# A change to a kernel

A Trainium2 kernel in raw Bass. Each change is traced through the code before it is run; then its result is given, and at the end why.

## The inputs

From the reference program:

~~~python
D_MODEL = 1024
BATCH = 1
SEQ = 1024
DEPTH = 1
CHUNK = 64
PLE_DIM = 256
D_CONV = D_MODEL
CONV_WIDTH = 31
D_POOL = D_MODEL
N_POOL_GROUPS = 4
POOL_GROUP = D_POOL // N_POOL_GROUPS
POOL_WINDOWS = (2, 4, 8, 16)
N_BRANCHES = 2
D_IN = 2 * D_CONV + D_POOL + N_BRANCHES * D_MODEL
N_EXPERTS = 64
TOP_K = 8
N_GROUPS = 8
TOPK_GROUPS = 4
D_EXPERT = 256
D_SHARED = 256
ROUTED_SCALE = 2.5
MOE_BLOCK = 128
NORM_EPS = 1e-6
kernel_name = 'hybrid_conv_pool_moe_block'
_drawn_inputs = setup_inputs
def setup_inputs(seed: int = 0) -> dict:
    key = jax.random.key(seed)
    ks = iter(jax.random.split(key, 40))
    L, D = DEPTH, D_MODEL
    def nrm(shape, scale):
        return jax.random.normal(next(ks), shape, jnp.float32) * scale
    def gain(shape):
        return 1.0 + nrm(shape, 0.05)
    return {
        'x': nrm((BATCH, SEQ, D), 1.0),
        'p': nrm((DEPTH, BATCH, SEQ, PLE_DIM), 1.0),
        'g_mix': gain((L, D)),
        'w_in': nrm((L, D, D_IN), D ** -0.5),
        'b_in': nrm((L, D_IN), 0.02),
        'w_dw': nrm((L, CONV_WIDTH, D_CONV), CONV_WIDTH ** -0.5),
        'b_dw': nrm((L, D_CONV), 0.02),
        'g_cln': gain((L, D_CONV)),
        'b_cln': nrm((L, D_CONV), 0.02),
        'w_conv_out': nrm((L, D_CONV, D), D_CONV ** -0.5),
        'b_conv_out': nrm((L, D), 0.02),
        'w_pool': nrm((L, N_POOL_GROUPS, POOL_GROUP, POOL_GROUP), POOL_GROUP ** -0.5),
        's_pool': 1.0 + nrm((L, D_POOL), 0.1),
        'w_out': nrm((L, D, D), D ** -0.5),
        'g_ffn': gain((L, D)),
        'w_router': nrm((L, D, N_EXPERTS), D ** -0.5),
        'b_router': nrm((L, N_EXPERTS), 0.01),
        'w_e_gate': nrm((L, N_EXPERTS, D, D_EXPERT), D ** -0.5),
        'w_e_up': nrm((L, N_EXPERTS, D, D_EXPERT), D ** -0.5),
        'w_e_down': nrm((L, N_EXPERTS, D_EXPERT, D), D_EXPERT ** -0.5),
        'w_s_gate': nrm((L, D, D_SHARED), D ** -0.5),
        'w_s_up': nrm((L, D, D_SHARED), D ** -0.5),
        'w_s_down': nrm((L, D_SHARED, D), D_SHARED ** -0.5),
        'g_ple': gain((L, D)),
        'w_ple_gate': nrm((L, D, D), D ** -0.5),
        'w_ple': nrm((L, PLE_DIM, D), PLE_DIM ** -0.5),
        'g_final': gain((D,)),
    }
def setup_inputs(seed=0):
    import zlib
    import numpy as np
    out = dict(_drawn_inputs(seed))
    spreads = {}
    factors = {'g_ple': 8.0}
    for name, (base, spread) in spreads.items():
        noise = np.random.default_rng([zlib.crc32(name.encode()), seed]).standard_normal(out[name].shape)
        drawn = base * np.exp(spread * noise) if base else spread * noise
        out[name] = __import__('jax').numpy.asarray(drawn.astype(out[name].dtype))
    for name, factor in factors.items():
        out[name] = (out[name] * factor).astype(out[name].dtype)
    return out
~~~

## The kernel

This version passes the check below. Parts that the changes do not touch are left out, as marked.

~~~python
import concourse.bass as bass
from concourse import mybir
from contextlib import ExitStack
import math
F32 = mybir.dt.float32
F32R = mybir.dt.float32r
I32 = mybir.dt.int32
U32 = mybir.dt.uint32
ALU = mybir.AluOpType
ACT = mybir.ActivationFunctionType
AX = mybir.AxisListType
P = 128
D = 1024
S = 1024
KC = D // P
HALF = 512
NH = S // HALF
# ... lines 18 to 20 left out
WINDOWS = (2, 4, 8, 16)
# ... lines 22 to 29 left out
E, GROUPS, TOP_GROUPS, TOP_K, FF = 64, 8, 4, 8, 256
# ... lines 31 to 33 left out
EX = E + 3
NT = S // P
TE, TK = NT * E, NT * TOP_K
LESS = 64
# ... lines 38 to 42 left out
def wait_at(eng, sem, value, gate):
    eng.wait_ge(sem, value)
    eng.sem_inc(gate, 1)
# ... lines 46 to 50 left out
    def at(self, name, offset, shape, dtype):
        size = 4 * math.prod(shape[1:])
        assert offset % 32 == 0 and offset + size <= self.top, (name, offset + size, self.top)
        t = self.nc.alloc_sbuf_tensor_at(name, shape, dtype, offset=self.base + offset)
        return t.ap() if hasattr(t, "ap") and callable(t.ap) else t[:]
KB = 1024
CONST = 0
RUN = 3840
# ... lines 59 to 73 left out
def dense_chunk(nc, ks, wh, wl, x_hi, x_lo, out, before=None):
    for i, k in enumerate(ks):
        if before:
            before(i)
        cols = slice(i * P, (i + 1) * P)
        for h in range(NH):
            t = slice(h * HALF, (h + 1) * HALF)
# ... lines 81 to 85 left out
def build(nc, i, out):
# ... lines 87 to 89 left out
    off = [CONST]
# ... lines 91 to 101 left out
    wcount = const("wcount", len(WINDOWS) * UPAD).rearrange("p (g t) -> p g t", g=len(WINDOWS))
    upper = const("upper", P)
# ... lines 104 to 110 stand in the diff
    w_hi = m.at("w_hi", W_HI, [P, 2, D], F32R)
    w_lo = m.at("w_lo", W_LO, [P, 2, D], F32R)
    gates = [ctx.enter_context(nc.semaphore(f"past_wait_{n}")) for n in ("sp", "pe", "pool", "act", "dve")]
    banks = [ctx.enter_context(nc.psum_tensor(f"bank{b}", [P, 2, HALF], F32)) for b in range(4)]
# ... lines 115 to 125 left out
    def split_weights(pool, n):
# ... lines 127 to 132 left out
        nc.gpsimd.tensor_tensor(w_lo[:, s], raw[:, s], w_hi[:, s], ALU.subtract).then_inc(w_split, 1)
# ... lines 134 to 141 left out
    with ExitStack() as c:
        sem = lambda n: first_sems.new(f"first_{n}")
# ... lines 144 to 159 left out
        def _(sp):
# ... lines 161 to 173 left out
        def _(pool):
# ... lines 175 to 189 left out
        def _(act):
# ... lines 191 to 204 left out
            for k in range(KC):
                act.wait_ge(scaled, k + 1)
                nc.scalar.copy(x_hi[:, k, :], ht[:, k % 2]).then_inc(rounded, 1)
# ... lines 208 to 212 left out
        def _(pe):
# ... lines 214 to 229 left out
            for n in range(1, FIRST):
                pe.wait_ge(w_split, n + 1)
                if n == 3:
                    pe.wait_ge(rooted, NH)
                dense_chunk(nc, range(KC), w_hi[:, n % 2], w_lo[:, n % 2], xu_hi, xu_lo, slots[n]).then_inc(done, 1)
        @block.vector
        def _(dve):
            dve.wait_ge(gains, 16 * len(early_small))
            for k in range(KC):
                dve.wait_ge(raw_rounded, k + 1)
                nc.vector.scalar_tensor_tensor(out=xu_lo[:, k, :], in0=res[:, k, :], scalar=g_mix[:, k:k + 1], in1=xu_hi[:, k, :],
                                               op0=ALU.mult, op1=ALU.subtract).then_inc(raw_low, 1)
# ... lines 242 to 248 left out
            dve.wait_ge(inverse, NH)
# ... lines 250 to 257 left out
            def split(k):
                dve.wait_ge(rounded, k + 1)
                nc.vector.tensor_tensor(x_lo[:, k, :], ht[:, k % 2], x_hi[:, k, :], ALU.subtract).then_inc(low, 1)
# ... lines 261 to 289 left out
    wp_raw = m.at("wp_raw", CONST + 4 * KB, [P, 4 * P], F32)
    wp_hi, wp_lo = m.at("wp_hi", CONST + 6 * KB, [P, 4 * P], F32R), m.at("wp_lo", CONST + 8 * KB, [P, 4 * P], F32R)
# ... lines 292 to 297 left out
    run_sq = m.at("run_sq", CONST + RUN, [P, S], F32)
    wr = m.at("wr", CONST + RUN + 4 * KB, [P, KC, E + 1], F32)
# ... lines 300 to 302 left out
    spare_d = [nc.dram_tensor(f"spare_rows{q}", (S + P, 8), I32).ap() for q in range(3)]
# ... lines 304 to 306 left out
    lane_at, block_at = [CONST + 6 * KB, FREE + 12 * KB, FREE + 92 * KB], [FREE + q * KB for q in (16, 22, 84)]
# ... lines 308 to 311 left out
    beyond_i = m.at("beyond_i", FREE + 22 * KB, [P, TE], I32)
# ... lines 313 to 325 left out
    table = m.at("table", CONST + 5376, [P, COLS], I32)
    score, sel, masked = (m.at(n, CONST + (4 + 2 * j) * KB, [P, TE], F32) for j, n in enumerate(("score", "sel", "masked")))
# ... lines 328 to 332 left out
    before, m1 = small("before", GROUPS * GROUPS), small("m1", E)
    ramp, own = small("ramp", LISTS + 1), small("own", 1)
    m2, dup, g_score, g_keep, g_pen = (small(n, E) for n in ("m2", "dup", "gsc", "keep", "pen"))
    top8, place_i, block_of, lane_of = small("top8", TK), small("place_i", TK, I32), small("block_of", TK), small("lane_of", TK)
    den, token, vacant = small("den", NT), small("token", NT), m.at("vacant", CONST + 6 * KB, [P, LISTS], F32)
    rt8, inv8 = small("rt8", NT), m.at("inv8", FREE + 31 * KB, [P, NT], F32)
    count, blocks_f, cum, slot_f = (small(n, EX) for n in ("count", "blocks", "cum", "slotf"))
    count_i = small("counti", EX, I32)
# ... lines 341 to 344 left out
    UP = 2 * FF * KC
    DOWN = FF // P * D
# ... lines 347 to 349 left out
    XK, FK = X_HI // KB, FREE // KB
# ... lines 351 to 354 left out
    dh = [spot("dn_hi0", XK + 56, DOWN, F32R), spot("dn_hi1", FK + 8, DOWN, F32R)]
    dl = [spot("dn_lo0", XK + 80, DOWN, F32R), spot("dn_lo1", FK + 16, DOWN, F32R)]
# ... lines 357 to 359 left out
    low_sum, g_sum = spot("low_sum", FK + 84, 2 * FF), spot("g_sum", FK + 86, 2 * FF)
    hid, sgm = spot("hid", FK + 72, FF), spot("sgm", FK + 73, FF)
    hth, htl = spot("hth", FK + 74, FF, F32R), spot("htl", FK + 75, FF, F32R)
    y = [spot("y0", FK + 76, D), spot("y1", FK + 88, D), spot("y2", FK + 92, D)]
    o8 = [FREE + 96 * KB]
    def room(name, n, dtype=F32):
# ... lines 366 to 371 stand in the diff
    assert o8[0] <= XG0
# ... lines 373 to 378 stand in the diff
    wg_lo = [spot(f"wg_lo{k}", w_rooms[k], D, F32R) for k in range(KC)]
# ... lines 380 to 391 left out
    g_row = m.at("g_row", CONST + 6 * KB, [P, D], F32)
    sum1, root1, inv1, sum2, root2, inv4 = (m.at(n, CONST + 5184 + 32 * q, [P, NT], F32)
                                            for q, n in enumerate(("sum1", "root1", "inv1", "sum2", "root2", "inv4")))
    G = len(WINDOWS)
    CO, OUT, END, ALL = IN_CHUNKS, IN_CHUNKS + KC, IN_CHUNKS + 2 * KC, IN_CHUNKS + 2 * KC + 4
    at = {kind_ch: n for n, kind_ch in enumerate(IN_ORDER)}
# ... lines 398 to 402 left out
    with ExitStack() as c:
        sem = mix_sem
        normed_last = sem("normed_last")
        read, glu, tap, padded, window = sem("read"), sem("glu"), sem("tap"), sem("padded"), sem("window")
# ... lines 407 to 411 left out
        wp_in, wp_rounded, wp_split = sem("wp_in"), sem("wp_rounded"), sem("wp_split")
# ... lines 413 to 419 left out
        sem = lambda n: sems.new(f"route_{n}")
# ... lines 421 to 433 left out
        sem = lambda n: sems.new(f"expert_{n}")
        gate_kept = sem("gate_kept")
        gu_in = [[sem(f"gu_in{s}_{p}") for p in range(PIECES)] for s in range(2)]
        dn_in = [sem("dn_in0"), sem("dn_in1")]
        gu_rounded, gu_split = sem("gu_rounded"), sem("gu_split")
        dn_rounded, dn_split = sem("dn_rounded"), sem("dn_split")
# ... lines 440 to 443 left out
        h_flipped, h_rounded, h_split, downed, y_read = (
# ... lines 445 to 451 stand in the diff
        acc1_in, acc0_in = [sem("acc1_in0"), sem("acc1_in1")], [sem("acc0_in0"), sem("acc0_in1")]
# ... lines 453 to 458 left out
        halves = [slice(h * HALF, (h + 1) * HALF) for h in range(NH)]
# ... lines 460 to 462 left out
        stored = lambda k: 32 * ROOM[:k].count(ROOM[k])
        lg3 = slots[3].rearrange("p (t e) -> p t e", t=NT)
        def plan_of(eng, e):
            _, values = nc.values_load_multi_w_load_instructions(
                plan[0:1, bass.ds(e, 1), :].rearrange("p a x -> p (a x)"), engines=[eng.engine], min_val=0, max_val=COLS - 2)
            return values
        def further(b, j):
            return nc.s_assert_within(b + j, 0, COLS - 2, skip_runtime_bounds_check_because=(
                "the experts' blocks are at most E + (S * TOP_K - 9 * (LESS + 1)) / LESS together"))
        @block.sync
        def _(sp):
            def load_group(g):
                if g:
                    sp.wait_ge(wp_split, g)
                sp.dma_start(wp_raw[:], i["w_pool"][:, g * 4 * P:(g + 1) * 4 * P]).then_inc(wp_in, 16)
# ... lines 478 to 499 left out
            for n in range(FIRST + 2, ALL):
                load_chunk(sp, n)
                if n == OUT:
                    sp.wait_ge(grouped, KC)
                    sp.dma_start(wr[:, :, 0:E], i["w_router"]).then_inc(wp_in, 16)
# ... lines 505 to 519 left out
            sp.dma_start(sdn_raw.rearrange("p (f n) -> p f n", n=D), i["w_s_down"].rearrange("f p n -> p f n")
                         ).then_inc(wp_in, 16)
# ... lines 522 to 524 left out
            pieces = [slice(p * PIECE, (p + 1) * PIECE) for p in range(PIECES)]
            sp.wait_ge(done, ALL)
            for e in range(2):
                for p, w in enumerate(pieces):
                    sp.dma_start(rg[e][:, w], i["w_gu"][e][:, w]).then_inc(gu_in[e][p], 16)
# ... lines 530 to 536 stand in the diff
            with sp.Fori(1, E // 2) as r:
                for s in range(2):
# ... lines 539 to 542 left out
                    wait_at(sp, dn_split, r * 4 + (2 * s - 2), g)
                    sp.dma_start(rd[1 - s][:], flat_row(i["w_dn"], r * 2 + (s - 1))).then_inc(dn_in[1 - s], 16)
            sp.wait_ge(dn_split, 2 * (E - 1))
# ... lines 546 to 562 left out
                sp.dma_start(out[n * P:(n + 1) * P, cols], out_t[n % 2][:, cols]).then_inc(out_stored[n % 2], 16)
            sp.wait_ge(wg_rounded, 1)
# ... lines 565 to 570 stand in the diff
                if n >= 3:
                    sp.wait_ge(out_made, n - 2)
                    store(n - 3, slice(0, D))
            for n in range(NT - 3, NT - 1):
                sp.wait_ge(out_made, n + 1)
                store(n, slice(0, D))
# ... lines 577 to 585 left out
        def _(pool):
# ... lines 587 to 603 left out
            def average(ch):
# ... lines 605 to 608 left out
                window_step(nc.gpsimd.tensor_tensor(mixed[:, ch], last[:, UPAD:], ub[:, UPAD:], ALU.subtract))
# ... lines 610 to 614 left out
            def split_group(g):
# ... lines 616 to 618 left out
                nc.gpsimd.tensor_tensor(wp_lo[:], wp_raw[:], wp_hi[:], ALU.subtract).then_inc(wp_split, 1)
                for k in range(2):
                    ch = 2 * g + k
                    pool.wait_ge(q_rounded, ch + 1)
                    nc.gpsimd.tensor_tensor(q_lo[:, k], mixed[:, ch], q_hi[:, k], ALU.subtract).then_inc(q_split, 1)
# ... lines 624 to 632 left out
            for n in range(FIRST + 1, END + 2):
# ... lines 634 to 652 left out
                if n == OUT + 1:
                    pool.wait_ge(grouped, KC)
                    nc.gpsimd.memset(wr[:, :, E:E + 1], 0.0)
                    pool.wait_ge(wp_in, 16 * (G + 1))
# ... lines 657 to 681 left out
            nc.gpsimd.memset(xg[0][:], 0.0).then_inc(emptied, 1)
            pool.wait_ge(gs_made, 2)
            pool.wait_ge(chosen, 1)
            nc.gpsimd.memset(xg[1][:], 0.0).then_inc(emptied, 1)
            pool.wait_ge(plan_made, 1)
            second = plan_of(pool, 1)[0]
            g = gates[2]
            def gather(q, b, count_sem, count, rows_read=None):
# ... lines 690 to 693 left out
                wait_at(pool, count_sem, count, g)
                nc.gpsimd.indirect_dma_start(xg[q][:], None, h2_d, bass.IndirectOffsetOnAxis(ap=cur[q][:], axis=0),
                                             bounds_check=S - 1, oob_is_err=False).then_inc(gathered[q], 16)
            def scatter(a, q, b):
                nc.gpsimd.tensor_copy(cur[3 + q][:], table[:, bass.ds(b, 1)]).then_inc(picked_y, 1)
                wait_at(pool, picked_y, b + 1, g)
                wait_at(pool, y_read, b + 2, g)
                nc.gpsimd.indirect_dma_start(acc_d[a], bass.IndirectOffsetOnAxis(ap=cur[3 + q][:], axis=0), y[q][:], None,
                                             bounds_check=S - 1, oob_is_err=False, compute_op=ALU.add).then_inc(scattered[q], 16)
            for q in range(3):
                pool.wait_ge(rows_out[q], 32 * ROOM.count(q))
            pool.wait_ge(gates_out, 16)
            pool.wait_ge(table_made, 1)
            pool.wait_ge(emptied, 2)
            gather(0, 0, picked, 1)
            gather(1, second, picked, 2)
            nc.gpsimd.memset(dh[1][:].bitcast(F32), 0.0).then_inc(emptied, 1)
            nc.gpsimd.memset(dl[1][:].bitcast(F32), 0.0).then_inc(emptied, 1)
            nc.gpsimd.memset(xg[2][:], 0.0).then_inc(emptied, 1)
            pool.wait_ge(emptied, 5)
            with pool.If(plan_of(pool, 0)[1] > 1):
# ... lines 715 to 717 left out
                                             ).then_inc(scattered[q], 16)
            pool.wait_ge(res_out[0], 16)
            pool.wait_ge(res_out[1], 16)
            pool.wait_ge(res_out[2], 16 * (KC - 2))
            pool.wait_ge(sd_read, KC)
            nc.gpsimd.memset(hid[:], 0.0).then_inc(hidden, 1)
            pool.wait_ge(flipped, 1)
            gather(0, plan_of(pool, 2)[0], picked, 3, 1)
# ... lines 726 to 732 stand in the diff
                    with pool.If(more <= 1):
                        with pool.If(next_more > 1):
                            gather(2, further(b, 2), picked_x, behind + 1)
                    wait_at(pool, scattered[s], r * 16 + 16, g)
                    wait_at(pool, scattered[2], behind * 16 + 16, g)
                    scatter(s, s, b)
                    with pool.If(more > 1):
                        with pool.Fori(1, more) as j:
                            bj = further(b, j)
                            with pool.If(j < more - 1):
                                wait_at(pool, gathered[2], (behind + j) * 16, g)
                                gather(2, further(bj, 1), picked_x, behind + j + 1, bj + 2)
                            with pool.If(j >= more - 1):
                                with pool.If(next_more > 1):
                                    wait_at(pool, gathered[2], (behind + j) * 16, g)
                                    gather(2, further(bj, 2), picked_x, behind + j + 1, bj + 2)
# ... lines 749 to 755 stand in the diff
            pool.sem_inc(acc_ready, 1)
            scatter(0, 0, b)
# ... lines 758 to 760 left out
            pool.sem_inc(acc_ready, 1)
        @block.tensor
        def _(pe):
# ... lines 764 to 781 left out
            def total_of(src, slot, signal):
                for h in range(NH):
                    t = slice(h * HALF, (h + 1) * HALF)
                    last = nc.tensor.matmul(slots[slot][:, t], ones[:], src[:, t], start=True, stop=True)
                last.then_inc(signal, 1)
            def group(g):
# ... lines 788 to 792 left out
                for oc in range(2):
# ... lines 794 to 796 left out
                    for k in range(2):
                        cols = slice(k * 256 + oc * P, k * 256 + oc * P + P)
                        for h in range(NH):
                            t = slice(h * HALF, (h + 1) * HALF)
# ... lines 801 to 824 left out
            def logits(k):
# ... lines 826 to 828 left out
                for h in range(NH):
                    t = slice(h * HALF, (h + 1) * HALF)
                    nc.tensor.matmul(slots[2][0:E + 1, t], wr[:, k, :], res1[:, k, t], start=(k == 0), stop=False)
            def sum_of_squares(src, last):
                for h in range(NH):
                    t = slice(h * HALF, (h + 1) * HALF)
                    mm = nc.tensor.matmul(slots[2][0:E + 1, t], pick[:], src[:, t], start=False, stop=last)
# ... lines 836 to 943 left out
            def flip_less():
                for k in range(KC):
                    last = nc.tensor.transpose(X_L[:, k], xg[2][0:LESS, k * P:(k + 1) * P], ident[0:LESS, 0:LESS])
                last.then_inc(flipped, 1)
            def up_less(s):
                for k in range(KC):
                    x, w = slice(k * P, (k + 1) * P), slice(k * 2 * FF, (k + 1) * 2 * FF)
# ... lines 951 to 953 left out
            def flip_hidden(b):
                wait_at(pe, hidden, b + 1, g)
                for f in range(FF // P):
                    last = nc.tensor.transpose(H_T[:, f * P:(f + 1) * P], hid[:, f * P:(f + 1) * P], ident[:])
                last.then_inc(h_flipped, 1)
            def up_high(q, s, k):
                x, w = slice(k * P, (k + 1) * P), slice(k * 2 * FF, (k + 1) * 2 * FF)
                nc.tensor.matmul(G_P[q], xh[q][:, x], gh[s][:, w], start=(k == 0), stop=False)
                return nc.tensor.matmul(G_P[q], xh[q][:, x], gl[s][:, w], start=False, stop=(k == KC - 1))
            def up_low(q, s, k):
                x, w = slice(k * P, (k + 1) * P), slice(k * 2 * FF, (k + 1) * 2 * FF)
                nc.tensor.matmul(G_P[q], xl[q][:, x], gh[s][:, w], start=False, stop=False)
            def up(q, s, ks):
                for k in ks:
# ... lines 968 to 970 left out
                    if not k:
# ... lines 972 to 992 stand in the diff
            pe.wait_ge(gathered[0], 16)
            flip_rows(0)
            pe.wait_ge(sd_read, KC - 1)
            pe.wait_ge(emptied, 4)
# ... lines 997 to 1003 stand in the diff
                    wait_at(pe, gu_split, r * 8 + (4 * s + 2), g)
# ... lines 1005 to 1008 left out
                    with pe.If(more > 1):
# ... lines 1010 to 1017 stand in the diff
                            flip_hidden(bj)
                            wait_at(pe, x_split, bj + 2, g)
                            up_less(s)
# ... lines 1021 to 1028 stand in the diff
                for k in range(PLE // P):
                    x = slice(k * S + n * P, k * S + (n + 1) * P)
                    for h in range(NH):
                        w = slice(2 * S + k * D + h * HALF, 2 * S + k * D + (h + 1) * HALF)
# ... lines 1033 to 1044 left out
            def gate_product(n):
# ... lines 1046 to 1050 left out
                for h in range(NH):
                    o, t = slots[n % 2][:, halves[h]], halves[h]
                    for k in range(KC):
# ... lines 1054 to 1057 left out
                        x = slice(k * P, (k + 1) * P)
                        nc.tensor.matmul(o, xt_hi[n % 2][:, x], wg_hi[k][:, t], start=(k == 0), stop=False)
# ... lines 1060 to 1072 stand in the diff
            embed(7)
            for n in range(NT):
                gate_product(n)
        @block.scalar
        def _(act):
# ... lines 1078 to 1099 left out
            def round_group(g):
                act.wait_ge(wp_in, 16 * (g + 1))
# ... lines 1102 to 1105 left out
                nc.scalar.copy(wp_hi[:], wp_raw[:]).then_inc(wp_rounded, 1)
                for k in range(2):
                    ch = 2 * g + k
                    act.wait_ge(window, pool_steps[ch + 1])
                    nc.scalar.copy(q_hi[:, k], mixed[:, ch]).then_inc(q_rounded, 1)
# ... lines 1111 to 1121 left out
            act.sem_inc(read, FIRST)
# ... lines 1123 to 1155 left out
            for k in range(KC):
                act.wait_ge(swished, k + 1)
                nc.scalar.copy(x_hi[:, k, :], conv[:, k]).then_inc(a_rounded, 1)
            take(6)
            take(7)
            for ch in range(KC):
                act.wait_ge(merged, ch + 1)
                nc.scalar.copy(y_hi[:, ch, :], mixed[:, ch]).then_inc(y_rounded, 1)
            for s in range(2):
                act.wait_ge(staged[s], 16 * KC)
            def keep_rows(k):
# ... lines 1167 to 1169 left out
                nc.scalar.copy(x1_cols[k][:], row_slot(k)).then_inc(rows_kept, 1)
# ... lines 1171 to 1177 left out
            for k in range(KC):
# ... lines 1179 to 1182 left out
                if k >= 6:
                    act.wait_ge(rows_out[k - 6], 32 * ROOM.count(k - 6))
# ... lines 1185 to 1190 left out
            nc.scalar.copy(lg[0:E + 1, :], slots[2][0:E + 1, :]).then_inc(lg_out, 1)
# ... lines 1192 to 1196 left out
            def take_up(c):
                act.wait_ge(done, END + c + 1)
                nc.scalar.copy((gs[0][:], us[:, 0], gs[1][:], us[:, 1])[c], slots[c % 2]).then_inc(shared_read, 1)
            def round_weights(n):
# ... lines 1201 to 1204 left out
                nc.scalar.copy(w_hi[:, s], raw[:, s]).then_inc(w_rounded, 1)
# ... lines 1206 to 1210 left out
            def shared_round(f):
                act.wait_ge(us_made, f + 1)
                nc.scalar.copy(sh_hi[:, f], us[:, f]).then_inc(sh_rounded, 1)
# ... lines 1214 to 1218 left out
            nc.scalar.copy(inv2[:], slots[3]).then_inc(inv_kept, 1)
            take_up(0)
            round_weights(END + 2)
            act.wait_ge(rows_out[2], 32 * ROOM.count(2))
            take_up(1)
            round_weights(END + 3)
            act.wait_ge(wp_in, 16 * (G + 2))
            nc.scalar.copy(sdn_hi[:], sdn_raw[:]).then_inc(sdn_rounded, 1)
# ... lines 1227 to 1251 left out
            def round_rows(q, b):
                wait_at(act, flipped, b + 2, g)
                nc.scalar.copy(xh[q][:], X_T).then_inc(x_rounded, 1)
            def round_less(b):
                wait_at(act, flipped, b + 2, g)
                nc.scalar.copy(x_both[:, :, 0:LESS], X_L).then_inc(x_rounded, 1)
            def keep_lows(b):
                wait_at(act, upped, b + 1, g)
                nc.scalar.copy(low_sum[0:LESS, :], G_P[2][LESS:P, :]).then_inc(lows_kept, 1)
            def swish_less(n):
                wait_at(act, folded, n, g)
                nc.scalar.activation(sgm[0:LESS, :], g_sum[0:LESS, 0:FF], ACT.Silu, scale=gate[2][0:LESS, 0:1]).then_inc(swished_g, 1)
            def round_hidden(b):
                wait_at(act, h_flipped, b + 1, g)
                nc.scalar.copy(hth[:], H_T).then_inc(h_rounded, 1)
            def swish_gate(q, b):
# ... lines 1268 to 1276 stand in the diff
            def round_down(s, p):
# ... lines 1278 to 1283 stand in the diff
                if p:
                    keep_shared(4 + p)
            act.wait_ge(flipped, 1)
            nc.scalar.copy(xh[0][:], X_T).then_inc(x_rounded, 1)
            act.wait_ge(res_out[0], 16)
# ... lines 1289 to 1295 stand in the diff
                            round_up(1 - s, p)
                    round_rows(1 - s, b)
# ... lines 1298 to 1302 left out
                    swish_gate(s, b)
                    with act.If(more > 1):
# ... lines 1305 to 1311 stand in the diff
                            round_hidden(bj)
                            wait_at(act, gate_kept, bj + 1, g)
                            keep_lows(bj)
                            swish_less(behind + j)
# ... lines 1316 to 1322 stand in the diff
            def read_embedding(n):
                act.wait_ge(ple_done, n + 1)
                nc.scalar.copy(ple[n][:], slots[n % 2]).then_inc(ple_read, 1)
# ... lines 1326 to 1344 left out
            def round_tokens(n):
# ... lines 1346 to 1348 left out
                nc.scalar.copy(xt_hi[n % 2][:], slots[3]).then_inc(xt_rounded, 1)
            def gate_sigmoid(n, h):
                act.wait_ge(gate_done, 2 * n + h + 1)
                act.wait_ge(inverted1, n + 1)
                if n >= 2:
# ... lines 1354 to 1364 stand in the diff
            round_tokens(0)
# ... lines 1366 to 1385 left out
        def _(dve):
            nc.vector.memset(a_buf[:, :, 0:PAD], 0.0).then_inc(tap, 1)
            dve.sem_inc(glu, 1)
# ... lines 1389 to 1433 left out
            for k in range(KC):
                dve.wait_ge(a_rounded, k + 1)
                nc.vector.tensor_tensor(x_lo[:, k, :], conv[:, k], x_hi[:, k, :], ALU.subtract).then_inc(a_low, 1)
            dve.wait_ge(grouped, KC)
            for ch in range(KC):
# ... lines 1439 to 1446 left out
                nc.vector.tensor_tensor(y_lo[:, ch, :], mixed[:, ch], y_hi[:, ch, :], ALU.subtract).then_inc(y_low, 1)
# ... lines 1448 to 1455 left out
            for ch in range(KC):
# ... lines 1457 to 1460 left out
                if ch >= 6:
                    dve.wait_ge(rows_out[ch - 6], 32 * ROOM.count(ch - 6))
                nc.vector.scalar_tensor_tensor(out=x_lo[:, ch, :], in0=res1[:, ch, :], scalar=g_ffn[:, ch:ch + 1],
                                               in1=x_hi[:, ch, :], op0=ALU.mult, op1=ALU.subtract).then_inc(h_low, 1)
# ... lines 1465 to 1468 left out
            def step(ins):
                n_rt[0] += 1
                ins.then_inc(rt, 1)
                dve.wait_ge(rt, n_rt[0])
# ... lines 1473 to 1483 left out
            def split_low(n):
                dve.wait_ge(w_rounded, n + 1)
                v.tensor_tensor(w_lo[:, n % 2], raw[:, n % 2], w_hi[:, n % 2], ALU.subtract).then_inc(w_split, 1)
# ... lines 1487 to 1512 left out
            for t in range(NT):
                e, k = slice(t * E, (t + 1) * E), slice(t * TOP_K, (t + 1) * TOP_K)
                last = v.max(top8[:, k], masked[:, e])
            step(last)
            for t in range(NT):
                e, k = slice(t * E, (t + 1) * E), slice(t * TOP_K, (t + 1) * TOP_K)
# ... lines 1519 to 1521 left out
            dve.sem_inc(chosen, 1)
# ... lines 1523 to 1538 left out
            def split_shared(f):
                dve.wait_ge(sh_rounded, f + 1)
                v.tensor_tensor(sh_lo[:, f], us[:, f], sh_hi[:, f], ALU.subtract).then_inc(sh_split[f], 1)
# ... lines 1542 to 1548 left out
            step(v.memset(count[:], 1.0))
            step(v.tensor_tensor(count[:, 0:E], sel[:, (NT - 1) * E:], tot[:, (NT - 1) * E:], ALU.add))
            step(v.tensor_scalar(count_i[:], count[:], float(LESS - 1), None, ALU.add))
            step(v.tensor_scalar(count_i[:], count_i[:], 6, None, ALU.logical_shift_right))
            step(v.tensor_copy(blocks_f[:], count_i[:]))
            step(v.tensor_scalar(blocks_f[:], blocks_f[:], -1.0, 1.0, ALU.add, ALU.max))
            step(v.memset(slot_f[:], 1.0))
            step(v.tensor_tensor_scan(cum[:], slot_f[:], blocks_f[:], 0.0, ALU.mult, ALU.add))
            step(v.tensor_tensor(cum[:], cum[:], blocks_f[:], ALU.subtract))
# ... lines 1558 to 1561 left out
            step(v.scalar_tensor_tensor(out=sel[:], in0=flags[0][:], scalar=float(P - LESS), in1=sel[:], op0=ALU.mult, op1=ALU.add))
# ... lines 1563 to 1565 left out
            for t in range(NT):
                e, k = slice(t * E, (t + 1) * E), slice(t * TOP_K, (t + 1) * TOP_K)
# ... lines 1568 to 1575 left out
            v.tensor_tensor(sdn_lo[:], sdn_raw[:], sdn_hi[:], ALU.subtract).then_inc(sdn_split, 1)
            split_shared(0)
            shared_gate(1)
            for n in range(NT):
                if n >= HOTS:
                    dve.wait_ge(listed, n - HOTS + 1)
                mine = slice(n * TOP_K, (n + 1) * TOP_K)
# ... lines 1583 to 1587 left out
                if n == 1:
                    shared_product(1)
# ... lines 1590 to 1595 stand in the diff
            step(v.tensor_scalar(blocks_f[:], blocks_f[:], -1.0, None, ALU.add))
            step(v.tensor_tensor_scan(count[:], slot_f[:], blocks_f[:], 0.0, ALU.mult, ALU.add))
            step(v.tensor_tensor(count[:], count[:], blocks_f[:], ALU.subtract))
            step(v.tensor_copy(plan[:, :, 2], count[:]))
            dve.sem_inc(plan_made, 1)
# ... lines 1601 to 1609 left out
            def split_rows(q, b, e):
# ... lines 1611 to 1615 left out
                nc.vector.tensor_tensor(xl[q][:], X_T, xh[q][:], ALU.subtract).then_inc(x_split, 1)
            def split_less(b, e):
# ... lines 1618 to 1622 left out
                nc.vector.tensor_tensor(x_both[:, :, LESS:P], X_L, x_both[:, :, 0:LESS], ALU.subtract).then_inc(x_split, 1)
            def fold(n):
                wait_at(dve, lows_kept, n, g)
                nc.vector.tensor_tensor(g_sum[0:LESS, :], G_P[2][0:LESS, :], low_sum[0:LESS, :], ALU.add).then_inc(folded, 1)
            def hide_less(b):
# ... lines 1628 to 1636 stand in the diff
                nc.vector.scalar_tensor_tensor(out=hid[:], in0=G_P[q][:, FF:2 * FF], scalar=gate[q][:, 1:2], in1=sgm[:],
                                               op0=ALU.mult, op1=ALU.mult).then_inc(hidden, 1)
            def split_up(s, p, count):
                w = slice(p * PIECE, (p + 1) * PIECE)
                wait_at(dve, gu_rounded, count, g)
# ... lines 1642 to 1648 stand in the diff
            for p in range(PIECES):
                split_up(0, p, p + 1)
# ... lines 1651 to 1653 left out
            nc.vector.tensor_tensor(xl[0][:], X_T, xh[0][:], ALU.subtract).then_inc(x_split, 1)
            dve.wait_ge(res_out[1], 16)
# ... lines 1656 to 1664 stand in the diff
                    with dve.If(more > 1):
                        split_less(b + 1, e)
                    for p in range(2, 4):
# ... lines 1668 to 1682 stand in the diff
                                       op0=ALU.mult, op1=ALU.subtract).then_inc(wg_split, 1)
            for k in range(6):
# ... lines 1685 to 1689 left out
            def split_tokens(n):
# ... lines 1691 to 1693 left out
                v.tensor_tensor(xt_lo[n % 2][:], slots[3], xt_hi[n % 2][:], ALU.subtract).then_inc(xt_split, 1)
# ... lines 1695 to 1697 left out
            def add_embedding(n):
                for h, t in enumerate(halves):
                    dve.wait_ge(sig_made, 2 * n + h + 1)
                    v.tensor_tensor(sig_t[n % 2][:, t], sig_t[n % 2][:, t], ple[n][:, t], ALU.mult).then_inc(ple_mixed, 1)
# ... lines 1702 to 1707 stand in the diff
                if n >= 2:
                    dve.wait_ge(out_stored[n % 2], 16 * (n // 2))
# ... lines 1710 to 1716 stand in the diff
            split_gate(6)
            split_gate(7)
# ... lines 1719 to 1733 left out
def lay_out(v):
# ... lines 1735 to 1750 left out
    o["g_final"] = c(np.broadcast_to(v["g_final"], (P, D)))
# ... lines 1752 to 1775 left out
~~~

## The check

Each version is built for the chip and then run in the instruction-level simulator with its race detector on. The run must end, and the outputs must be finite and agree with the reference within bounds. A version can fail by a data race, a semaphore race, a deadlock, NaN or inf, wrong values, a read of memory that it has not written, or a refusal by the build. The simulator fills memory that was never written with NaN and refuses most reads of bytes that still belong to an earlier tile.

## Change 1, to the kernel above

~~~diff
--- before.py
+++ after.py
@@ -104,7 +104,7 @@
     pick = const("pick", E + 1)
     rbias = const("c_b_router", E)
     assert off[0] <= CONST + RUN
-    plan = m.at("plan", CONST + 4 * KB, [P, EX * 4], I32).rearrange("p (e x) -> p e x", x=4)
+    plan = m.at("plan", CONST + RUN, [P, EX * 5], I32).rearrange("p (e x) -> p e x", x=5)
     x_hi = m.at("x_hi", X_HI, [P, KC, S], F32R)
     x_lo = m.at("x_lo", X_LO, [P, KC, S], F32R)
     raw = m.at("w_raw", W_RAW, [P, 2, D], F32)
@@ -366,6 +366,8 @@
         t = m.at(name, o8[0], [P, n], dtype)
         o8[0] += (4 * n + 31) // 32 * 32
         return t
+    y_under = m.at("y_under", CONST + 6 * KB, [P, D], F32)
+    hth_both = hth.rearrange("p (f c) -> p f c", f=FF // P)
     xg = [m.at("xg0", XG0, [P, D + GATES], F32)] + [room(f"xg{q}", D + GATES) for q in (1, 2)]
     gate = [room(f"gate{q}", 2) for q in range(3)]
     cur = [room(f"cur{q}", 1, I32) for q in range(6)]
@@ -373,6 +375,7 @@
     X_T, Y_P, H_T = slots[0], slots[2], slots[3][:, 0:FF]
     X_L = slots[0][:, 0:KC * LESS].rearrange("p (k c) -> p k c", k=KC)
     G_P = [slots[1][:, 0:2 * FF], slots[1][:, 2 * FF:4 * FF], slots[3][:, 2 * FF:4 * FF]]
+    H_L = H_T.rearrange("p (f c) -> p f c", f=FF // P)
     LAST = E
     w_rooms = [XK + 64 + 4 * k for k in range(4)] + [XK + 4 * k for k in range(4)]
     wg_raw = [spot(f"wg_raw{k}", w_rooms[k], D) for k in range(KC)]
@@ -445,7 +448,7 @@
             sem(n) for n in ("h_flipped", "h_rounded", "h_split", "downed", "y_read"))
         scattered = [sem(f"scattered{q}") for q in range(3)]
         plan_made, emptied = sem("plan_made"), sem("emptied")
-        lows_kept, folded = sem("lows_kept"), sem("folded")
+        lows_kept, folded, y_lows = sem("lows_kept"), sem("folded"), sem("y_lows")
         sem = lambda n: sems.new(f"last_{n}")
         wg_in, wg_rounded, wg_split = sem("wg_in"), sem("wg_rounded"), sem("wg_split")
         ple_done, ple_read, acc_ready = sem("ple_done"), sem("ple_read"), sem("acc_ready")
@@ -530,7 +533,6 @@
                 if not e:
                     sp.dma_start(rd[0][:], i["w_dn"][0]).then_inc(dn_in[0], 16)
             sp.wait_ge(table_made, 1)
-            sp.dma_start(g_row[:], i["g_final"]).then_inc(wp_in, 16)
             for n in range(NT):
                 sp.wait_ge(sd_read, n + 1)
                 sp.dma_start(acc_d[1][n * P:(n + 1) * P, :], shared_row[:, n, :]).then_inc(res_out[min(n, 2)], 16)
@@ -565,6 +567,7 @@
             for load in (load_acc1, load_acc0):
                 for n in range(2):
                     load(n)
+            sp.dma_start(g_row[:], i["g_final"]).then_inc(wp_in, 16)
             for n in range(2, NT):
                 load_acc1(n)
                 load_acc0(n)
@@ -726,7 +729,7 @@
             with pool.Fori(0, E // 2) as r:
                 for s in range(2):
                     e = r * 2 + s
-                    b, more, behind, ahead = plan_of(pool, e)
+                    b, more, behind, ahead, _ = plan_of(pool, e)
                     next_more = plan_of(pool, e + 1)[1]
                     wait_at(pool, gathered[1 - s], (r + (1 + s)) * 16, g)
                     gather(1 - s, ahead, picked, e + 4, b + 2)
@@ -749,7 +752,7 @@
                             wait_at(pool, scattered[1 - s], r * 16 + (16 * s + 16), g)
                             wait_at(pool, scattered[2], (behind + j) * 16, g)
                             scatter(1 - s, 2, bj)
-            b, _, behind, _ = plan_of(pool, LAST)
+            b, _, behind, _, _ = plan_of(pool, LAST)
             pool.wait_ge(scattered[0], 16 * (E // 2 + 1))
             wait_at(pool, scattered[2], behind * 16 + 16, g)
             pool.wait_ge(scattered[1], 16 * (E // 2 + 1))
@@ -972,21 +975,22 @@
                         up_low(q, s, k)
                 if k == KC - 1:
                     last.then_inc(upped, 1)
-            def down(b, s):
-                wait_at(pe, h_rounded, b + 1, g)
+            def down(b, s, weights, rows_64):
+                def term(x, w, start, stop):
+                    for h in range(NH):
+                        o = Y_P[:, h * HALF:(h + 1) * HALF]
+                        for f in range(FF // P):
+                            mm = nc.tensor.matmul(o, x[:, f * P:(f + 1) * P], w[:, f * D + h * HALF:f * D + (h + 1) * HALF],
+                                                  start=start and f == 0, stop=stop and f == FF // P - 1)
+                    return mm
+                wait_at(pe, dn_rounded, weights, g)
+                wait_at(pe, h_split, b + 2, g)
                 wait_at(pe, y_read, b + 1, g)
-                for h in range(NH):
-                    o = Y_P[:, h * HALF:(h + 1) * HALF]
-                    for f in range(FF // P):
-                        x, w = slice(f * P, (f + 1) * P), slice(f * D + h * HALF, f * D + (h + 1) * HALF)
-                        nc.tensor.matmul(o, hth[:, x], dh[s][:, w], start=(f == 0), stop=False)
-                        nc.tensor.matmul(o, hth[:, x], dl[s][:, w], start=False, stop=False)
-                    if h == 0:
-                        wait_at(pe, h_split, b + 2, g)
-                    for f in range(FF // P):
-                        x, w = slice(f * P, (f + 1) * P), slice(f * D + h * HALF, f * D + (h + 1) * HALF)
-                        last = nc.tensor.matmul(o, htl[:, x], dh[s][:, w], start=False, stop=(f == 1))
-                last.then_inc(downed, 1)
+                term(hth, dh[s], True, False)
+                with pe.If(rows_64 <= 1):
+                    term(htl, dh[s], False, False)
+                wait_at(pe, dn_split, weights, g)
+                term(hth, dl[s], False, True).then_inc(downed, 1)
             for n in range(5, KC):
                 shared_down(n, 0)
                 shared_down(n, 1)
@@ -997,7 +1001,7 @@
             with pe.Fori(0, E // 2) as r:
                 for s in range(2):
                     e = r * 2 + s
-                    b, more, behind, _ = plan_of(pe, e)
+                    b, more, behind, _, more_last = plan_of(pe, e)
                     wait_at(pe, gathered[1 - s], (r + (1 + s)) * 16, g)
                     wait_at(pe, x_split, b + 1, g)
                     flip_rows(1 - s)
@@ -1010,8 +1014,7 @@
                         wait_at(pe, gathered[2], (behind + 1) * 16, g)
                         wait_at(pe, x_split, b + 2, g)
                         flip_less()
-                    wait_at(pe, dn_split, e * 2 + 2, g)
-                    down(b, 1 - s)
+                    down(b, 1 - s, e * 2 + 2, more_last)
                     with pe.If(more > 1):
                         with pe.Fori(1, more) as j:
                             bj = further(b, j)
@@ -1021,8 +1024,7 @@
                             with pe.If(j < more - 1):
                                 wait_at(pe, gathered[2], (behind + j + 1) * 16, g)
                                 flip_less()
-                            wait_at(pe, dn_split, e * 2 + 4, g)
-                            down(bj, s)
+                            down(bj, s, e * 2 + 4, j)
             def embed(n):
                 if n >= 2:
                     pe.wait_ge(ple_read, n - 1)
@@ -1060,13 +1062,12 @@
                         nc.tensor.matmul(o, xt_lo[n % 2][:, x], wg_hi[k][:, t], start=False, stop=False)
                         last = nc.tensor.matmul(o, xt_hi[n % 2][:, x], wg_lo[k][:, t], start=False, stop=(k == KC - 1))
                     last.then_inc(gate_done, 1)
-            b = plan_of(pe, LAST)[0]
+            b, _, _, _, more_last = plan_of(pe, LAST)
             flip_hidden(b)
             wait_at(pe, x_split, b + 1, g)
             pe.wait_ge(gu_split, 4 * (E + 1))
             embed(0)
-            pe.wait_ge(dn_split, 2 * E + 2)
-            down(b, 1)
+            down(b, 1, 2 * E + 2, more_last)
             for n in range(1, KC - 1):
                 embed(n)
             flip_tokens(0)
@@ -1268,9 +1269,12 @@
                 wait_at(act, gate_kept, b + 1, g)
                 wait_at(act, upped, b + 1, g)
                 nc.scalar.activation(sgm[:], G_P[q][:, 0:FF], ACT.Silu, scale=gate[q][:, 0:1]).then_inc(swished_g, 1)
-            def read_y(q, b):
+            def read_y(q, b, rows_64):
                 wait_at(act, downed, b + 1, g)
-                nc.scalar.copy(y[q][:], Y_P).then_inc(y_read, 1)
+                with act.If(rows_64 <= 1):
+                    nc.scalar.copy(y[q][:], Y_P).then_inc(y_read, 1)
+                with act.If(rows_64 > 1):
+                    nc.scalar.copy(y_under[0:LESS, :], Y_P[LESS:P, :]).then_inc(y_lows, 1)
             def round_up(s, p):
                 w = slice(p * PIECE, (p + 1) * PIECE)
                 nc.scalar.copy(gh[s][:, w], rg[s][:, w]).then_inc(gu_rounded, 1)
@@ -1278,6 +1282,7 @@
                 w = slice(p * PIECE, (p + 1) * PIECE)
                 nc.scalar.copy(dh[s][:, w], rd[s][:, w]).then_inc(dn_rounded, 1)
             act.sem_inc(y_read, 1)
+            act.sem_inc(dn_rounded, 2)
             for p in range(PIECES):
                 act.wait_ge(gu_in[0][p], 16)
                 round_up(0, p)
@@ -1289,7 +1294,7 @@
             with act.Fori(0, E // 2) as r:
                 for s in range(2):
                     e = r * 2 + s
-                    b, more, behind, _ = plan_of(act, e)
+                    b, more, behind, _, more_last = plan_of(act, e)
                     def round_next(ps):
                         for p in ps:
                             wait_at(act, gu_in[1 - s][p], (r + (1 + s)) * 16, g)
@@ -1305,7 +1310,7 @@
                         round_less(b + 1)
                     round_next(range(2, PIECES))
                     wait_at(act, scattered[s], r * 16 + 16, g)
-                    read_y(s, b)
+                    read_y(s, b, more_last)
                     with act.If(more > 1):
                         with act.Fori(1, more) as j:
                             bj = further(b, j)
@@ -1316,7 +1321,7 @@
                             with act.If(j < more - 1):
                                 round_less(bj + 1)
                             wait_at(act, scattered[2], (behind + j) * 16, g)
-                            read_y(2, bj)
+                            read_y(2, bj, j)
             def round_gate(k):
                 act.wait_ge(wg_in, 16 * KC)
                 nc.scalar.mul(wg_hi[k][:], wg_raw[k][:], g_ple[:, k:k + 1]).then_inc(wg_rounded, 1)
@@ -1354,11 +1359,11 @@
                     act.wait_ge(added2, 2 * (n - 1))
                 nc.scalar.activation(sig_t[n % 2][:, halves[h]], slots[n % 2][:, halves[h]], ACT.Sigmoid, scale=inv1[:, n:n + 1]
                                      ).then_inc(sig_made, 1)
-            b = plan_of(act, LAST)[0]
+            b, _, _, _, more_last = plan_of(act, LAST)
             round_hidden(b)
             read_embedding(0)
             act.wait_ge(scattered[0], 16 * (E // 2 + 1))
-            read_y(0, b)
+            read_y(0, b, more_last)
             for n in range(1, 7):
                 round_gate(n - 1)
                 read_embedding(n)
@@ -1590,6 +1595,8 @@
                 if n == 2:
                     split_shared(1)
             step(v.tensor_copy(plan[:, :, 1], blocks_f[:]))
+            step(v.memset(plan[:, 0:1, 4], 1))
+            step(v.tensor_copy(plan[:, 1:EX, 4], blocks_f[:, 0:EX - 1]))
             step(v.tensor_copy(plan[:, :, 0], cum[:]))
             step(v.tensor_copy(plan[:, 0:E, 3], cum[:, 3:EX]))
             step(v.memset(plan[:, E:, 3], 0))
@@ -1628,9 +1635,16 @@
                 wait_at(dve, swished_g, b + 1, g)
                 nc.vector.scalar_tensor_tensor(out=hid[0:LESS, :], in0=g_sum[0:LESS, FF:2 * FF], scalar=gate[2][0:LESS, 1:2],
                                                in1=sgm[0:LESS, :], op0=ALU.mult, op1=ALU.mult).then_inc(hidden, 1)
-            def split_hidden(b):
+            def split_hidden(b, rows_64):
                 wait_at(dve, h_rounded, b + 1, g)
-                nc.vector.tensor_tensor(htl[:], H_T, hth[:], ALU.subtract).then_inc(h_split, 1)
+                with dve.If(rows_64 <= 1):
+                    nc.vector.tensor_tensor(htl[:], H_T, hth[:], ALU.subtract).then_inc(h_split, 1)
+                with dve.If(rows_64 > 1):
+                    nc.vector.tensor_tensor(hth_both[:, :, LESS:P], H_L[:, :, 0:LESS], hth_both[:, :, 0:LESS], ALU.subtract
+                                            ).then_inc(h_split, 1)
+            def fold_y(q, n):
+                wait_at(dve, y_lows, n, g)
+                nc.vector.tensor_tensor(y[q][0:LESS, :], Y_P[0:LESS, :], y_under[0:LESS, :], ALU.add).then_inc(y_read, 1)
             def hide(q, b):
                 wait_at(dve, swished_g, b + 1, g)
                 wait_at(dve, gate_kept, b + 1, g)
@@ -1642,7 +1656,7 @@
                 nc.vector.tensor_tensor(gl[s][:, w], rg[s][:, w], gh[s][:, w], ALU.subtract).then_inc(gu_split, 1)
             def split_down(s, p, count):
                 w = slice(p * PIECE, (p + 1) * PIECE)
-                wait_at(dve, dn_rounded, count, g)
+                wait_at(dve, dn_rounded, count + 2, g)
                 nc.vector.tensor_tensor(dl[s][:, w], rd[s][:, w], dh[s][:, w], ALU.subtract).then_inc(dn_split, 1)
             dve.sem_inc(h_split, 1)
             dve.sem_inc(dn_split, 2)
@@ -1656,9 +1670,9 @@
             with dve.Fori(0, E // 2) as r:
                 for s in range(2):
                     e = r * 2 + s
-                    b, more, behind, _ = plan_of(dve, e)
+                    b, more, behind, _, more_last = plan_of(dve, e)
                     split_rows(1 - s, b, e + 1)
-                    split_hidden(b)
+                    split_hidden(b, more_last)
                     for p in range(2):
                         split_up(1 - s, p, r * 8 + (4 * s + 5 + p))
                     hide(s, b)
@@ -1668,15 +1682,22 @@
                         split_up(1 - s, p, r * 8 + (4 * s + 5 + p))
                     for p in range(DOWN // PIECE):
                         split_down(s, p, e * 2 + (p + 1))
+                    with dve.If(more_last > 1):
+                        fold_y(s, behind)
                     with dve.If(more > 1):
                         with dve.Fori(1, more) as j:
                             bj = further(b, j)
-                            split_hidden(bj)
+                            split_hidden(bj, j)
                             fold(behind + j)
                             hide_less(bj)
                             with dve.If(j < more - 1):
                                 split_less(bj + 1, e)
-            split_hidden(plan_of(dve, LAST)[0])
+                            with dve.If(j > 1):
+                                fold_y(2, further(behind, j - 1))
+            b, _, behind, _, more_last = plan_of(dve, LAST)
+            split_hidden(b, more_last)
+            with dve.If(more_last > 1):
+                fold_y(0, behind)
             def split_gate(k):
                 dve.wait_ge(wg_rounded, k + 1)
                 v.scalar_tensor_tensor(out=wg_lo[k][:], in0=wg_raw[k][:], scalar=g_ple[:, k:k + 1], in1=wg_hi[k][:],
@@ -1702,6 +1723,8 @@
                     dve.wait_ge(ple_mixed, 2 * n + h + 1)
                     v.tensor_tensor(x_row[n % ROWS][:, t], x_row[n % ROWS][:, t], sig_t[n % 2][:, t], ALU.add).then_inc(added2, 1)
             def finish(n):
+                if n == 0:
+                    dve.wait_ge(wp_in, 16 * (G + 3))
                 dve.wait_ge(rooted2, n + 1)
                 v.reciprocal(inv4[:, n:n + 1], root2[:, n:n + 1]).then_inc(inverted2, 1)
                 dve.wait_ge(inverted2, n + 1)
@@ -1710,7 +1733,6 @@
                 for t in halves if n == NT - 1 else [slice(0, D)]:
                     v.scalar_tensor_tensor(out=out_t[n % 2][:, t], in0=x_row[n % ROWS][:, t], scalar=inv4[:, n:n + 1], in1=g_row[:, t],
                                            op0=ALU.mult, op1=ALU.mult).then_inc(out_made, 1)
-            dve.wait_ge(wp_in, 16 * (G + 3))
             make_row(0)
             make_row(1)
             split_tokens(0)
~~~

### Trace

1. Hunks in order.
- `plan` moves from CONST+4 KB to CONST+RUN and grows to EX*5 words.
- New SBUF `y_under` at CONST+6 KB, [P, D]; view `hth_both`.
- View `H_L` of `H_T` (slots[3]).
- New semaphore `y_lows`.
- The SP load of `g_row` (`wp_in` +16) moves from before the expert loop to after the first acc loads.
- Pool, PE, ACT and DVE unpack five plan values.
- `down` is regrouped into three `term`s, one conditional, with waits on `dn_rounded`, `h_split`, `y_read`, `dn_split`; the `h_rounded` wait goes.
- `read_y` branches on `rows_64`; ACT adds `sem_inc(dn_rounded, 2)`.
- DVE writes `plan[:, :, 4]`; `split_hidden` branches; new `fold_y`; `split_down` waits `count + 2`.
- The `wp_in` wait moves into `finish(0)`.

2. Space of `plan`. EX = 67, 67*5*4 = 1340 bytes, from 3840 (a multiple of 32) to 5180. `sum1` starts at 5184 and `table` at 5376. The old range 4096..5168 grows by 3840..4096 and 5168..5180. `run_sq` owned 3840 earlier and also covered the old range; the constants stop at RUN by `assert off[0] <= CONST + RUN`. It fits with 4 bytes to spare.

3. Column 4. `memset(plan[:, 0:1, 4], 1)` and a copy of `blocks_f[0:EX-1]` stand before `blocks_f` is decremented, so `more_last[e] = more[e-1]`, and 1 for e = 0. Both are `step`s ahead of `sem_inc(plan_made, 1)`.

4. What each `down` handles. `down(b, 1 - s, ...)` at expert e uses the weights of expert e-1, so it finishes that expert's last block: 128 rows if `more[e-1]` = 1, else 64. In the j loop `down(bj, s, ..., j)` finishes block j-1 of expert e: j = 1 is the full first block, j > 1 a 64-row block. `rows_64 > 1` matches both cases.

5. `dn_rounded` and `dn_split`. DOWN = 2048; `split_down` counts `e*2 + (p+1)`, two pieces an expert. At e = 0 PE waits `dn_rounded` ≥ 2, met by the new `sem_inc`; `dh[1]` and `dl[1]` were zeroed under `emptied` ≥ 4. At e = 1 it waits ≥ 4: preset plus expert 0's two rounds. Inner downs wait e*2+4, expert e's rounds. LAST waits 130 = 2 + 128. DVE's `count + 2` gives 3 and 4 at e = 0. Both the preset and the rounds come from ACT, and every wait value counts all earlier increments. The call of `round_down` is left out.

6. Removed `h_rounded` wait. `split_hidden` waits `h_rounded` ≥ b+1 and raises `h_split` to b+2 (preset 1) in either branch, once. PE's `h_split` ≥ b+2 therefore covers the write of `hth`. The next `flip_hidden` into `H_T` follows that wait in PE order.

7. PSUM accumulation. `Y_P` halves are 512 fp32, one bank each. `start and f == 0` sets the first flag once per half, in the first term only; later terms accumulate. The Trainium skill (PSUM — Partial Sum Buffer) states that a first matmul clears bits only in its own bank. Sums for 64 rows: partitions 0..63 get hi·(dh+dl), 64..127 get lo·(dh+dl), added by `fold_y`. The extra lo·dl term is tiny. ACT's read of `Y_P[64:128]` precedes DVE's read of `Y_P[0:64]` through `y_lows`.

8. `y_lows` counts. `behind[e]` is the exclusive sum of (more−1). Take more[0] = 3, more[1] = 1. At e = 0, j = 2, ACT increments to 1 and DVE waits `behind + j − 1` = 1. At e = 1, `more_last` = 3, ACT reaches 2 and DVE waits `behind` = 2. `y_read` still rises once a block, from ACT or DVE. The write of `y[q]` by DVE follows ACT's `scattered` waits through `y_lows`. Rows 64..127 of `y[q]` stay stale; their table indices come from left-out lines, and the scatter has `bounds_check=S - 1`.

9. Deadlock? DVE at e runs `split_hidden(b)`, `split_down`, then `fold_y(s, behind)`, which needs `downed` ≥ b+1. That down needs `h_split` b+2 (earlier on DVE), `y_read` b+1 (the previous fold, earlier on DVE, or ACT's full copy), and expert e−1's weights. ACT's `round_down(s)` feeding `split_down` stands in left-out lines ahead of `read_y`, by the printed order. Inner loop: `fold_y` comes after `split_hidden(bj)` and `split_less`, whose `flip_less` PE issues before `down(bj)`. No cycle shows.

10. `hth` rewriting. DVE writes `hth_both[:, :, 64:128]` after ACT's full copy (`h_rounded`). ACT's next `round_hidden` waits `h_flipped`, from a transpose issued after `down`; the Trainium skill (TensorE: Matmul & The Clock Gate) says matmuls end in program order. The operand has one PSUM input and one SBUF input, as in `split_less`.

11. `y_under` against earlier owners of CONST+6..10 KB, among them `vacant`, `sel`, `masked`, `lane_at[0]`. Its first write is inside the expert loop, after `downed`, which depends on gathers behind `table_made`. The old `g_row` load into the same bytes needed only `table_made`. Successive writes: ACT's copy waits `downed` b+1, PE waited `y_read` b+1, the previous fold's completion.

12. Does `g_row` overwrite `y_under` too early? Same address, CONST+6 KB. The last accesses are ACT's `read_y(0, b, more_last)` and DVE's `fold_y(0, behind)` when more[63] > 1; otherwise an earlier fold. The load follows `load_acc1(0,1)` and `load_acc0(0,1)`. Pool does `sem_inc(acc_ready, 1)`, then `scatter(0, 0, b)` with `wait_at(pool, y_read, b + 2, g)`, then a second `sem_inc(acc_ready, 1)`. The second increment therefore follows the last fold. `scatter(0, ...)` writes `acc_d[0]`, which the passing code must finish before `load_acc0` reads it. The bodies of the load functions are left out. The printed `sp.wait_ge(wg_rounded, 1)` also helps: ACT's `round_gate(0)` stands after `read_y(0, b, ...)`, which waited `downed` ≥ b+1, covering all folds but the last.

13. The moved `wp_in` wait. `16 * (G + 3)` counts four groups, `wr`, `sdn_raw`, `g_row`: 7 loads, matching. `finish(0)` waits before its first read of `g_row`. SP issues the load after four acc loads and before any `out_made` wait; `load_acc1(2)` comes afterwards, so nothing SP needs first depends on `finish`. ACT's wait `16 * (G + 2)` now has no seventh load near it.

14. Build. Five values from `plan_of` add a register per call, with `max_val=COLS - 2` bounding `more`. `further(behind, j - 1)` is of the accepted form. Nested `If` inside `Fori` exists already. The register total cannot be formed from the printed lines.

15. Weighing. No fault follows from the printed lines. The riskiest new access is the `g_row` DMA over `y_under`; it is closed by `wait_at(pool, y_read, b + 2, g)` ahead of the second `acc_ready` increment, on which reading `acc_d[0]` depends. Lesser risks are register use and the detector's view of branch-dependent `y_read` producers. The forecast is a pass.

Verdict before the run: it passes the check (chance of passing: 70 in 100).

### Result

The version read memory that it had not written, or went out of bounds.

~~~text
RuntimeError: Attempt to read data for sbuf tensor y1_670 (id: 159) accessed memory that's potentially conflicting with
  - shared_row_610 (line 54, 
~~~

## Trying a fix

The message says that a read of `y1` touches bytes still held by `shared_row`; it is cut inside that entry, so any further owner is unseen. At e = 1, `read_y(s, b, more_last)` takes expert 0's last block. With more[0] > 1, the changed `read_y` writes only `y_under`, and `fold_y` writes `y[1][0:LESS, :]`. This is the first write of `y[1]`, so rows 64 to 127 remain `shared_row` bytes. `scatter(1, 1, b)` then reads all of `y[q][:]`. Step 8 called those rows stale, not unwritten. `y[0]` starts with more_last = 1 and `y[2]` with j = 1, both full copies. A repair must write `y[1]` once, after the `res_out` waits and before its first result. Beside Pool's `hid` memset, both orders are available.

~~~diff
--- before.py
+++ after.py
@@ -724,4 +724,6 @@
             pool.wait_ge(res_out[2], 16 * (KC - 2))
             pool.wait_ge(sd_read, KC)
+            nc.gpsimd.memset(y[1][:], 0.0).then_inc(emptied, 1)
+            pool.wait_ge(emptied, 6)
             nc.gpsimd.memset(hid[:], 0.0).then_inc(hidden, 1)
             pool.wait_ge(flipped, 1)
~~~

The `res_out` waits total eight stores from `shared_row`, so its bytes are free for the memset. Pool waits for that memset before raising `hidden`; PE's first `flip_hidden` needs `hidden`, and every later `downed` follows it, so ACT and DVE write `y[1]` afterwards. The sixth `emptied` increment comes after Pool's wait for five, safe for earlier waits. Remaining risks are an owner hidden by the cut message and a later fault in the branches of the new fold. Chance of passing: 80 in 100.

The patched version passed the check.

The pass bears out that `y[1]` lacked a first write in full; the patched version was not run on a chip. Later 64-row blocks still scatter stale rows, likely dropped by index, so the memset mostly quiets the check. "must write `y[1]` once" is too strict: rows 64 to 127 suffice, or a narrower `scatter`. Pool now waits for the memset before the `hid` one. That wait was not tested alone.

## Why change 1 failed

The stated check decides the case: it refuses most reads of bytes that still belong to an earlier tile, and it refused this read of `y1`. Before the change, the full copy in `read_y` always preceded the scatter. `more[0]` exceeds 1 from 129 tokens for expert 0, where the mean is 1024·8/64 = 128. Likely only the checker objects: stale rows appear to be dropped by `bounds_check=S - 1`, but the index lines are not printed and the chip is not run.

The trace in hindsight. Step 8 stood on the spot but took stale to mean written earlier under the name `y[q]`, and treated the bounds check on the destination index as if it excused the source read.

Its own example, more[0] = 3, is a failing case. Listing the first write of each of `y[0]`, `y[1]` and `y[2]` would have shown that only `y[1]` can start with a half write. Step 11 checked earlier owners for `y_under` alone. Step 15 gave its weight to the `g_row` DMA over `y_under`, which raised no fault in the patched version's run, and did not weigh the half write of `y[1]`. Its sentence "No fault follows from the printed lines" is false: the printed branches of `read_y`, `fold_y` and `scatter` show the unwritten rows as soon as more[0] exceeds 1. The counts of steps 2, 5, 8 and 13 hold.

To carry over. When a branch narrows a write to some partitions while the reader still takes the whole tile, find the first trip of each rotating buffer and check whether the narrow branch can be its first write under that name.
